# A change to a kernel

A Trainium2 kernel in Tile. Each change is traced through the code before it is run; then its result is given, and at the end why.

## The inputs

From the reference program:

~~~python
D_MODEL = 1024
BATCH = 1
SEQ = 256
DEPTH = 2
HEAD_DIM = 64
D_MIX = D_MODEL
DN_HEADS = 6
DN_WIDTH = DN_HEADS * HEAD_DIM
FX_HEADS = 6
FX_WIDTH = FX_HEADS * HEAD_DIM
POOL_GROUPS = 4
POOL_WIDTH = D_MIX - DN_WIDTH - FX_WIDTH
POOL_GROUP_DIM = POOL_WIDTH // POOL_GROUPS
POOL_WINDOWS = (2, 4, 8, 16)
CONV_WIDTH = 4
DN_CHUNK = 64
FX_BLOCK = 128
D_FF = 2816
N_EXPERTS = 8
TOP_K = 2
D_FF_EXPERT = 1536
N_DENSE = (DEPTH + 1) // 2
N_MOE = DEPTH // 2
EPS = 1e-6
N_IN = 4 * DN_WIDTH + 2 * DN_HEADS + 3 * FX_WIDTH + FX_HEADS + POOL_WIDTH
kernel_name = 'hybrid_deltanet_fox_pool_moe'
F32 = jnp.float32
_drawn_inputs = setup_inputs
def setup_inputs(seed: int = 0) -> dict:
    key = jax.random.key(seed)
    ks = list(jax.random.split(key, 32))
    counter = [0]
    def nk():
        counter[0] += 1
        return ks[counter[0] - 1]
    def nrm(shape, scale):
        return scale * jax.random.normal(nk(), shape, F32)
    def gain(shape):
        return 1.0 + nrm(shape, 0.05)
    L = DEPTH
    x = nrm((BATCH, SEQ, D_MODEL), 1.0)
    norm1 = gain((L, D_MODEL))
    w_in = nrm((L, D_MODEL, N_IN), D_MODEL ** -0.5)
    dn_conv = nrm((L, CONV_WIDTH, 3 * DN_WIDTH), CONV_WIDTH ** -0.5)
    dn_a_log = jnp.log(jax.random.uniform(nk(), (L, DN_HEADS), F32, 1.0, 16.0))
    dt0 = jnp.exp(jax.random.uniform(nk(), (L, DN_HEADS), F32, math.log(1e-3), math.log(1e-1)))
    dn_dt_bias = dt0 + jnp.log(-jnp.expm1(-dt0))
    dn_onorm = gain((L, HEAD_DIM))
    fx_qnorm = gain((L, HEAD_DIM))
    fx_knorm = gain((L, HEAD_DIM))
    fx_f_bias = 2.0 + nrm((L, FX_HEADS), 0.5)
    pool_w = nrm((L, POOL_GROUPS, POOL_GROUP_DIM, POOL_GROUP_DIM), POOL_GROUP_DIM ** -0.5)
    pool_scale = 1.0 + nrm((L, POOL_WIDTH), 0.1)
    w_out = nrm((L, D_MIX, D_MODEL), 0.5 * D_MIX ** -0.5)
    norm2 = gain((L, D_MODEL))
    ffn_gate = nrm((N_DENSE, D_MODEL, D_FF), D_MODEL ** -0.5)
    ffn_up = nrm((N_DENSE, D_MODEL, D_FF), D_MODEL ** -0.5)
    ffn_down = nrm((N_DENSE, D_FF, D_MODEL), 0.5 * D_FF ** -0.5)
    router = nrm((N_MOE, D_MODEL, N_EXPERTS), D_MODEL ** -0.5)
    moe_gate = nrm((N_MOE, N_EXPERTS, D_MODEL, D_FF_EXPERT), D_MODEL ** -0.5)
    moe_up = nrm((N_MOE, N_EXPERTS, D_MODEL, D_FF_EXPERT), D_MODEL ** -0.5)
    moe_down = nrm((N_MOE, N_EXPERTS, D_FF_EXPERT, D_MODEL), 0.5 * D_FF_EXPERT ** -0.5)
    return {'x': x, 'norm1': norm1, 'w_in': w_in, 'dn_conv': dn_conv, 'dn_a_log': dn_a_log,
            'dn_dt_bias': dn_dt_bias, 'dn_onorm': dn_onorm, 'fx_qnorm': fx_qnorm, 'fx_knorm': fx_knorm,
            'fx_f_bias': fx_f_bias, 'pool_w': pool_w, 'pool_scale': pool_scale, 'w_out': w_out,
            'norm2': norm2, 'ffn_gate': ffn_gate, 'ffn_up': ffn_up, 'ffn_down': ffn_down,
            'router': router, 'moe_gate': moe_gate, 'moe_up': moe_up, 'moe_down': moe_down}
def setup_inputs(seed=0):
    import zlib
    import numpy as np
    out = dict(_drawn_inputs(seed))
    spreads = {}
    factors = {'fx_qnorm': 3.781, 'fx_knorm': 3.669}
    for name, (base, spread) in spreads.items():
        noise = np.random.default_rng([zlib.crc32(name.encode()), seed]).standard_normal(out[name].shape)
        drawn = base * np.exp(spread * noise) if base else spread * noise
        out[name] = __import__('jax').numpy.asarray(drawn.astype(out[name].dtype))
    for name, factor in factors.items():
        out[name] = (out[name] * factor).astype(out[name].dtype)
    return out
~~~

## The kernel

This version passes the check below. Parts that the changes do not touch are left out, as marked.

~~~python
from contextlib import ExitStack
import numpy as np
import concourse.bacc as bacc
import concourse.bass as bass
import concourse.tile as tile
from concourse import mybir
from concourse.bass_utils import run_bass_kernel_spmd
F32 = mybir.dt.float32
F32R = mybir.dt.float32r
BF16 = mybir.dt.bfloat16
I32 = mybir.dt.int32
AF = mybir.ActivationFunctionType
ALU = mybir.AluOpType
AX = mybir.AxisListType
PSUM = bass.MemoryType.PSUM
D = 1024
T = 256
NH = 6
HD = 64
W = NH * HD
CONV = 4
FF = 2816
NF = FF // 128
NE = 8
FE = 1536
NFC = 4
NL = 5
EPS = 1e-6
NEG = -1e30
LN_EXP = "natural_log_exp_and_others"
GROUPS = [("zabf", 402, False), ("k", 384, True), ("v", 384, True), ("q", 384, True),
          ("fv", 384, False), ("fk", 384, True), ("fq", 384, True), ("p", 256, True)]
GOFF, GCOLS = {}, {}
_o = 0
# ... lines 35 to 37 left out
PIECE = 1152
AHEAD = 2000
RING = 6
BANKS = {"mix0": {"A": 3, "D": 3, "F": 2}, "mix1": {"A": 3, "D": 3, "F": 2},
         "dense": {"A": 4, "D": 2, "F": 2}, "all": {"A": 2, "D": 4, "F": 2}}
OUT_ORDER = (3, 4, 5, 6, 7, 0, 1, 2)
def k_cuts(n):
    step = PIECE // n
    return [(a, min(8, a + step)) for a in range(0, 8, step)]
class Cols:
    def __init__(self):
        self.parts, self.at, self.n = [], {}, 0
    def add(self, name, a):
        a = np.asarray(a, np.float32).reshape(128, -1)
        self.at[name] = (self.n, a.shape[1])
        self.parts.append(a)
        self.n += a.shape[1]
    def array(self):
        return np.ascontiguousarray(np.concatenate(self.parts, axis=1))
def shape_constants():
# ... lines 58 to 69 left out
    c.add("U64", (p[:, None] % 64) <= i64[None, :])
    c.add("mD", np.where((p[:, None] % 64) <= i64[None, :], 0.0, NEG))
    c.add("mC", np.where(p[None, :] <= p[:, None], 0.0, NEG))
    c.add("chunk", np.stack([p < 64, p >= 64], 1))
    c.add("half", np.stack([(p % 64) < 32, (p % 64) >= 32], 1))
    i32 = np.arange(32)
    c.add("join", ((p[:, None] % 32) < 16) & (i32[None, :] >= 16))
    c.add("eps", np.full((128, 1), EPS))
    t1 = np.arange(1, 17)
    for m, (w0, w1) in enumerate(((2, 4), (8, 16))):
        w = np.where(p < 64, w0, w1)
        c.add(f"rw{m}", 1.0 / w[:, None])
        c.add(f"rc{m}", 1.0 / np.minimum(t1[None, :], w[:, None]))
    r = Cols()
    e = np.arange(8)
    r.add("fold", (p[:, None] < 16) & (p[:, None] % 8 == e[None, :]))
    r.add("tok", np.stack([p + 1, p + 129], 1))
    r.add("iota", np.broadcast_to(np.arange(256.0), (128, 256)))
    r.add("lt", np.broadcast_to((e[None, :] < e[:, None]).reshape(1, 64), (128, 64)))
    r.add("room", np.broadcast_to(np.where(e < NL, 0.0, 64.0), (128, 8)))
    return c, r
def parameters(a, layer):
    c = Cols()
    rows = lambda v: np.broadcast_to(np.asarray(v)[None, :], (128, len(v)))
    two = lambda v: np.tile(np.asarray(v), 2)[:, None]
    c.add("conv", a["dn_conv"][layer].reshape(CONV, 9, 128).transpose(2, 1, 0))
    c.add("on", two(a["dn_onorm"][layer]))
    c.add("qg", two(a["fx_qnorm"][layer]))
    c.add("kg", two(a["fx_knorm"][layer]))
    c.add("ps", a["pool_scale"][layer].reshape(2, 128).T)
    c.add("dt", rows(a["dn_dt_bias"][layer]))
    c.add("al", rows(a["dn_a_log"][layer]))
    c.add("fb", rows(a["fx_f_bias"][layer]))
    pw = np.zeros((128, 2, 128), np.float32)
    for g in range(4):
        r = (g % 2) * 64
        pw[r:r + 64, g // 2, r:r + 64] = a["pool_w"][layer][g]
    c.add("pw", pw)
    return c
PAR_AT = {}
def pack(inputs):
    a = {k: np.asarray(v) for k, v in inputs.items()}
    L = a["w_in"].shape[0]
# ... lines 113 to 147 left out
ORDER = ("x", "gains", "cst", "rcst", "par0", "par1", "win", "wout", "ffn", "moe")
class Kernel:
    def __init__(self, ctx, tc, aps, out, dbg=None):
        self.tc, self.nc, self.d, self.out = tc, tc.nc, aps, out
        self.dbg = dbg
        pool = lambda n, b, **k: ctx.enter_context(tc.tile_pool(name=n, bufs=b, **k))
        self.cp = pool("const", 1)
        self.rp = pool("ring", RING)
        self.sp = pool("split", 4)
        self.big = pool("big", 2)
        self.sm = pool("small", 2)
        self.loads = self.more = 0
        self.guard = None
        self.phase_insts = []
    def dep(self, inst, on):
        self.tc.add_manual_dep(inst.ins, on.ins.name, mybir.DependencyInfo(
            mybir.DependencyClass.NoSync, mybir.DependencyReason.DATA), reason="issue order")
    def tables(self, name):
        g = self.nc.scalar.preload_act_table_set(name)
        for i in self.phase_insts:
            self.dep(g, i)
        if self.guard is not None:
            self.dep(g, self.guard)
        self.guard, self.phase_insts = g, []
    def act(self, out, in_, func, **k):
        i = self.nc.scalar.activation(out, in_, func, **k)
        if func not in (AF.Copy, AF.Square, AF.Identity):
            self.dep(i, self.guard)
            self.phase_insts.append(i)
        return i
    def c(self, name, r=slice(None)):
        o, n = PAR_AT["cst"][name]
        return self.cst[r, o:o + n]
    def rc(self, name):
        o, n = PAR_AT["rcst"][name]
        return self.rcst[:, o:o + n]
    def p(self, name, r=slice(None)):
        o, n = PAR_AT[self.layer][name]
        return self.par[self.layer][r, o:o + n]
    def copy(self, out, in_, scale=1.0):
        return self.nc.scalar.activation(out, in_, AF.Copy, scale=scale)
    def tt(self, out, a, b, op):
        return self.nc.vector.tensor_tensor(out, a, b, op=op)
    def mm(self, out, l, r, start=True, stop=True):
        self.nc.tensor.matmul(out, l, r, start=start, stop=stop)
    def mm3(self, out, lh, ll, rh, rl, start, stop):
        self.mm(out, lh, rh, start, False)
        self.mm(out, lh, rl, False, False)
        self.mm(out, ll, rh, False, stop)
    def ps(self, tag, name):
        return self.pp.tile([128, 512], F32, tag=tag, name=name, bufs=self.banks[tag])
    def psA(self, name):
        return self.ps("A", name)
    def psD(self, name):
        return self.ps("D", name)
    def psF(self, name):
        return self.ps("F", name)
    def dump(self, name, ap):
        if self.dbg and name in self.dbg:
            self.nc.sync.dma_start(self.dbg[name], ap)
    def load(self, ap, n):
        self.loads += 1
        if self.more and self.loads % (RING + self.more) >= RING:
            raw = self.wk.tile([128, PIECE], F32, tag="raw2", name="raw", bufs=self.more)
        else:
            raw = self.rp.tile([128, PIECE], F32, tag="raw", name="raw")
        self.nc.sync.dma_start(raw[:, :n], ap)
        return raw
    def whole(self, ap):
        n = ap.shape[1]
        with self.tc.high_priority(offset=AHEAD):
            return self.load(ap, n)[:, :n]
    def piece(self, ap):
        n = ap.shape[1]
        with self.tc.high_priority(offset=AHEAD):
            src = self.load(ap, n)[:, :n]
            hi = self.sp.tile([128, PIECE], F32R, tag="whi", name="whi")
            lo = self.sp.tile([128, PIECE], F32R, tag="wlo", name="wlo")
            parts = self.hi_lo(hi[:, :n], lo[:, :n], src)
        self.pieces += 1
        if 1 < self.pieces < 6:
            for i, last in zip(parts, self.split_h):
                self.dep(i, last)
        return hi, lo
    def hi_lo(self, hi, lo, src, scale=None):
        if scale is None:
            return self.copy(hi, src), self.tt(lo, src, hi.bitcast(F32), ALU.subtract)
        else:
            self.copy(hi, src, scale)
            self.nc.vector.scalar_tensor_tensor(lo, src, scale, hi.bitcast(F32), op0=ALU.mult, op1=ALU.subtract)
    def setup(self):
        nc, cp = self.nc, self.cp
        n = self.d["cst"].shape[1]
        self.cst = cp.tile([128, n], F32, name="cst")
        self.xs = [cp.tile([128, D], F32, name=f"xs{t}") for t in range(2)]
        self.par = [cp.tile([128, self.d[f"par{l}"].shape[1]], F32, name=f"par{l}t") for l in range(2)]
# ... lines 244 to 251 left out
        self.identb = cp.tile([128, 128], BF16, name="identb")
        nc.vector.tensor_copy(self.identb, self.ident)
        self.mD = cp.tile([128, 64], BF16, name="mDb")
        nc.vector.tensor_copy(self.mD, self.c("mD"))
        self.mC = cp.tile([128, 128], BF16, name="mCb")
        nc.vector.tensor_copy(self.mC, self.c("mC"))
    def rsqrt(self, out, v, n):
        nc = self.nc
        self.act(out, v, AF.Ln)
        self.act(out, out, AF.Exp, scale=-0.5)
        t = self.sm.tile([128, 16], F32, tag="nt", name="nt")[:, :n]
        self.tt(t, v, out, ALU.mult)
        self.tt(t, t, out, ALU.mult)
        nc.vector.tensor_scalar(t, t, -0.5, 1.5, op0=ALU.mult, op1=ALU.add)
        self.tt(out, out, t, ALU.mult)
    def gain(self, i):
        g = self.cp.tile([128, D], F32, tag="gain", name="gain", bufs=1)
        (self.nc.gpsimd if i else self.nc.sync).dma_start(g, self.d["gains"][i:i + 1].to_broadcast([128, D]))
        self.gains = g
    def norm(self, along=True):
# ... lines 272 to 274 left out
        hi = self.big.tile([128, 8, T], F32R, tag="Thi", name="hThi")
        lo = self.big.tile([128, 8, T], F32R, tag="Tlo", name="hTlo")
        for t in range(2):
            tk = slice(t * 128, t * 128 + 128)
            x = self.wk.tile([128, D], F32, tag="t4", name=f"xn{t}", bufs=self.n4)
# ... lines 280 to 287 left out
        ss = self.sm.tile([128, 4], F32, tag="ss", name="ss")
        junk = self.wk.tile([128, D], F32, tag="t4", name="junk", bufs=self.n4)
# ... lines 290 to 293 left out
        v = self.sm.tile([128, 2], F32, tag="nv", name="nv")
        nc.vector.tensor_scalar(v, ss[:, 0:2], 1.0 / D, EPS, op0=ALU.mult, op1=ALU.add)
        nc.vector.scalar_tensor_tensor(v, ss[:, 2:4], 1.0 / D, v, op0=ALU.mult, op1=ALU.add)
        self.r = self.sm.tile([128, 2], F32, tag="nr", name="nr")
        self.rsqrt(self.r, v, 2)
        if along:
            dr = self.wk.tile([128, 2, 128], F32, tag="dg", name="dr", bufs=1)
# ... lines 301 to 304 left out
            self.R = self.wk.tile([128, T], F32, name="R")
            self.copy(self.R, ps[:, :T])
        return xn, hi, lo
    def proj_tokens(self, g, hi, lo):
        n, o = GCOLS[g], GOFF[g]
        ps = [self.psA(f"ps_{g}{t}") for t in range(2)]
        cuts = k_cuts(n)
        ws = [self.piece(self.d["win"][self.layer, :, o + k0 * n:o + k1 * n]) for k0, k1 in cuts]
        for (k0, k1), (wh, wl) in zip(cuts, ws):
            for t in range(2):
                tk = slice(t * 128, t * 128 + 128)
                for k in range(k0, k1):
                    s = slice((k - k0) * n, (k - k0 + 1) * n)
                    self.mm3(ps[t][:, :n], hi[:, k, tk], lo[:, k, tk], wh[:, s], wl[:, s], k == 0, k == 7)
        return ps
    def proj_channels(self, g, hi, lo):
        for m in range(GCOLS[g] // 128):
            o = GOFF[g] + m * 1024
            wh, wl = self.piece(self.d["win"][self.layer, :, o:o + 1024])
            ps = self.psA(f"ps_{g}{m}")
            for k in range(8):
                s = slice(k * 128, k * 128 + 128)
                self.mm3(ps[:, :T], wh[:, s], wl[:, s], hi[:, k], lo[:, k], k == 0, k == 7)
            yield m, ps
    def gates(self, ps):
        nc, sm, wk = self.nc, self.sm, self.wk
        gp = nc.gpsimd.tensor_tensor
        gps = nc.gpsimd.tensor_scalar
        abf = sm.tile([128, 2, 18], F32, name="abf")
        for t in range(2):
            self.copy(abf[:, t], ps[t][:, 384:402], self.r[:, t:t + 1])
        zz = sm.tile([128, 2, 12], F32, name="zz")
# ... lines 337 to 340 left out
        y = sm.tile([128, 2, 12], F32, name="spy")
        self.act(y, zz, AF.Abs)
        self.act(y, y, AF.Exp, scale=-1.0)
        ln = sm.tile([128, 2, 12], F32, name="spl")
        self.act(ln, y, AF.Ln, bias=1.0)
        iu = sm.tile([128, 2, 12], F32, name="spi")
        self.act(iu, ln, AF.Exp, scale=-1.0)
        um = sm.tile([128, 2, 12], F32, name="spm")
# ... lines 349 to 352 left out
        sp = sm.tile([128, 2, 12], F32, name="sp")
        gps(sp, zz, 0.0, None, op0=ALU.max)
        gp(sp, sp, ln, op=ALU.add)
        ea = sm.tile([128, 6], F32, name="ea")
        self.act(ea, self.p("al"), AF.Exp)
        gps(ea, ea, -1.0, None, op0=ALU.mult)
        g = sm.tile([128, 2, 6], F32, name="g")
        gp(g, sp[:, :, 0:6], ea[:, None, :].to_broadcast([128, 2, 6]), op=ALU.mult)
        beta = sm.tile([128, 2, 6], F32, name="beta")
# ... lines 362 to 365 left out
        ps = self.psD("ps_G")
# ... lines 367 to 374 left out
        gs = sm.tile([128, 60], F32, name="gs")
        self.copy(gs, ps[:, 0:60])
        G = gs[:, 0:12]
        self.ncum = gs[:, 48:60]
        eG = sm.tile([128, 12], F32, name="eG")
        self.act(eG, G, AF.Exp)
        gd = sm.tile([128, 12], F32, name="gd")
        self.act(gd, gs[:, 12:24], AF.Exp)
        gp(gd, gd, beta.rearrange("p t h -> p (t h)"), op=ALU.mult)
        el = sm.tile([128, 2, 2, 3, 2], F32, name="el")
        self.act(el.rearrange("p c t a b -> p (c t a b)"), gs[:, 24:48], AF.Exp)
        el2 = sm.tile([128, 2, 2, 3], F32, name="el2")
# ... lines 387 to 391 left out
    def decays(self):
        nc, wk = self.nc, self.wk
        gf, beta, G = self.g, self.beta, self.G
        rG = wk.tile([128, 12, 64], F32, tag="s0", name="rG", bufs=1)
        self.tt(rG, gf[:, :, None].to_broadcast([128, 12, 64]), self.c("U64")[:, None, :].to_broadcast([128, 12, 64]), ALU.mult)
        E = wk.tile([128, 12, 64], F32, tag="s1", name="E", bufs=1)
# ... lines 398 to 406 left out
    def scaled(self, ps):
        x = self.wk.tile([128, T], F32, tag="px", name="px", bufs=2)
        self.tt(x, ps[:, :T], self.R, ALU.mult)
        return x
    def conv(self, g, m, ps, dest):
# ... lines 412 to 414 left out
        acc = self.wk.tile([128, T], F32, tag="cacc", name="cacc", bufs=4)
# ... lines 416 to 421 left out
        for j in range(1, 4):
# ... lines 423 to 425 left out
            else:
                last = self.wk.tile([128, T], F32, tag="cacc", name="last", bufs=4)
# ... lines 428 to 430 left out
    def silu(self, dest, x, eng):
        n = x.shape[-1]
        e = self.wk.tile([128, n], F32, tag="px" if n == T else "Pf", name="sig", bufs=2)
        self.act(e, x, AF.Exp, scale=-1.0)
        self.act(e, e, AF.Ln, bias=1.0)
        self.act(e, e, AF.Exp, scale=-1.0)
        eng.tensor_tensor(dest, x, e, op=ALU.mult)
    def rnorm(self, src, scale, tag, ps=None):
        sq = self.wk.tile([128, T], F32, tag="sq" + tag, name="sq", bufs=2)
        self.nc.scalar.activation(sq, src, AF.Square)
        if ps is None:
            ps = self.ps(tag, "ps_ss" + tag)
        self.mm(ps[:, :T], self.c("bd"), sq)
        r = self.wk.tile([128, T], F32, tag="rn" + tag, name="rn" + tag, bufs=2)
        self.act(r, ps[:, :T], AF.Ln, scale=scale, bias=self.c("eps"))
        self.act(r, r, AF.Exp, scale=-0.5)
        return r
    def delta_keys(self, kq):
        nc, wk = self.nc, self.wk
# ... lines 450 to 452 left out
        B = wk.tile([128, 12, 64], F32, tag="s2", name="B", bufs=1)
        self.gram(kq, 0, B, "D")
        h0, h1 = self.c("half")[:, 0:1], self.c("half")[:, 1:2]
        Bc = wk.tile([128, 1056], F32, tag="t4", name="Bc", bufs=self.n4)
        nc.gpsimd.memset(Bc, 0.0)
        U1 = wk.tile([128, 1056], F32, tag="t4", name="U1", bufs=self.n4)
# ... lines 459 to 464 left out
        N1 = wk.tile([128, 1056], F32, tag="t4", name="N1", bufs=self.n4)
# ... lines 466 to 468 left out
        for j in range(15):
            tmp = wk.tile([128, 128], F32, tag="tmp", name="tmp", bufs=2)
# ... lines 471 to 475 left out
        self.No = wk.tile([128, 12, 32], F32, tag="d1", name="No", bufs=6)
# ... lines 477 to 479 left out
        for t in range(2):
            x = wk.tile([128, 6, 64], F32, tag="d1", name=f"eGx{t}", bufs=6)
            self.copy(x, self.eG[:, t * 6:t * 6 + 6, None].to_broadcast([128, 6, 64]))
            ex.append(x)
        eGb = wk.tile([128, 3, T], F32, tag="s0", name="eGb", bufs=1)
# ... lines 485 to 490 left out
        self.kg = wk.tile([128, 3, T], F32, tag="s3", name="kg", bufs=1)
        self.tt(self.kg, kq[:, :, 0], self.eGb, ALU.mult)
        self.Kd = []
        for t in range(2):
# ... lines 495 to 497 left out
            kd = wk.tile([128, 6, 64], F32, tag="d1", name=f"Kd{t}", bufs=6)
# ... lines 499 to 502 left out
    def gram(self, kq, s, dest, tag):
        for t in range(2):
            for h2 in range(2):
                ps = self.ps(tag, "ps_KK")
                r = slice(h2 * 64, h2 * 64 + 64)
                for m in range(3):
                    for c in range(2):
                        n = slice((2 * t + c) * 64, (2 * t + c) * 64 + 64)
                        self.mm(ps[c * 64:c * 64 + 64, m * 64:m * 64 + 64], kq[r, m, 0, n], kq[r, m, s, n])
                e = slice(t * 6 + h2, t * 6 + 6, 2)
                self.tt(dest[:, e], ps[:, :192].rearrange("p (m i) -> p m i", m=3), self.E[:, e], ALU.mult)
    def delta_values(self, kq, vv):
        nc, wk = self.nc, self.wk
        self.V = []
        for t in range(2):
# ... lines 518 to 520 left out
            v = wk.tile([128, 6, 64], F32, tag="v1", name=f"V{t}", bufs=4)
            self.copy(v.rearrange("p h d -> p (h d)"), ps[:, :W])
            self.V.append(v)
        self.qd = wk.tile([128, 3, T], F32, tag="s5", name="qd", bufs=1)
        ps = self.psF("ps_sq")
        for m in range(3):
            sq = wk.tile([128, T], F32, tag="sqD", name="sq", bufs=2)
# ... lines 528 to 531 left out
        self.qn = self.sm.tile([128, 12], F32, name="qn")
        nc.vector.tensor_scalar(self.qn, ps[:, :12], HD * EPS, HD * EPS * EPS, op0=ALU.mult, op1=ALU.add)
        self.P = wk.tile([128, 12, 64], F32, tag="s6", name="P", bufs=1)
        self.gram(kq, 1, self.P, "F")
    def delta_solve(self):
        nc, wk = self.nc, self.wk
        B, U1 = self.B, self.U1
        h0, h1 = self.c("half")[:, 0:1], self.c("half")[:, 1:2]
        W2 = wk.tile([128, 1056], F32, tag="t4", name="W2", bufs=self.n4)
        nc.vector.transpose(W2[:, :1024].rearrange("p (a b) -> p a b", a=32), U1[:, :1024].rearrange("p (i r) -> p r i", r=32))
        W1 = wk.tile([128, 1056], F32, tag="t4", name="W1", bufs=self.n4)
# ... lines 543 to 546 left out
        ps = self.psD("ps_j1")
# ... lines 548 to 550 left out
        gj = wk.tile([128, 12, 32], F32, tag="d1", name="gj", bufs=6)
        self.copy(gj.rearrange("p m r -> p (m r)"), ps[:, :W])
        U32 = wk.tile([128, 12, 32], F32, tag="d1", name="U32", bufs=6)
        UT = wk.tile([128, 12, 32], F32, tag="d1", name="UT", bufs=6)
        ps = self.psD("ps_j3")
# ... lines 556 to 559 left out
        ps = self.psD("ps_j2")
# ... lines 561 to 564 left out
        U = wk.tile([128, 12, 64], F32, tag="s4", name="U", bufs=1)
        for a, h in ((0, h0), (32, h1)):
            nc.gpsimd.tensor_scalar(U[:, :, a:a + 32], U32, h, None, op0=ALU.mult)
        ps = self.psD("ps_l1")
        gt = wk.tile([128, 12, 32], F32, tag="d1", name="gt", bufs=6)
# ... lines 570 to 576 left out
        ps = self.psD("ps_l2")
# ... lines 578 to 585 left out
    def delta_scan(self, zs, ohi, olo):
        nc, wk = self.nc, self.wk
        St = []
        for i in range(2):
            x = wk.tile([128, 3, 128], F32, tag="S", name=f"S{i}", bufs=2)
            nc.gpsimd.memset(x, 0.0)
            St.append(x)
        S = None
        vt = po = None
        done = []
        def output(t, po):
            sq = wk.tile([128, 6, 64], F32, tag="d1", name="osq", bufs=6)
            nc.scalar.activation(sq.rearrange("p h d -> p (h d)"), po[:, :W], AF.Square)
            v = self.sm.tile([128, 6], F32, tag="ov", name="ov")
            nc.vector.tensor_reduce(v, sq, axis=AX.X, op=ALU.add)
            nc.vector.scalar_tensor_tensor(v, v, 1.0 / HD, self.qn[:, t * 6:t * 6 + 6], op0=ALU.mult, op1=ALU.add)
            rs = self.sm.tile([128, 6], F32, tag="ors", name="ors")
            self.rsqrt(rs, v, 6)
            og = wk.tile([128, 6, 64], F32, tag="d1", name="og", bufs=6)
# ... lines 605 to 611 left out
        for n in range(4):
# ... lines 613 to 615 left out
            if c == 0:
                po = self.psD("ps_o")
                vt = wk.tile([128, 6, 64], F32, tag="d1", name="vt", bufs=6)
# ... lines 619 to 647 left out
            if n < 3:
                S = S2
# ... lines 650 to 652 left out
    def log_decays(self, fk):
        for hs in ((0, 1), (2,)):
            ps = self.psF("ps_c")
            for h2, r in ((0, 64), (1, 0)):
                for i, hp in enumerate(hs):
                    for t in range(2):
                        o = i * T + t * 128
                        j = t * 6 + 2 * hp + h2
                        self.mm(ps[r:r + 1, o:o + 128], self.ncum[:, j:j + 1], self.ident)
                n = len(hs)
                self.copy(fk[h2][r:r + 1, hs[0]:hs[0] + n].rearrange("p m t -> p (m t)"), ps[r:r + 1, :n * T])
    def attention(self, fv, fk, fq, ohi, olo):
        nc, wk = self.nc, self.wk
        for h in range(6):
# ... lines 667 to 674 left out
            mx = self.sm.tile([128, 2], F32, tag="mx", name="mx")
# ... lines 676 to 680 left out
            P = wk.tile([128, 384], F32, tag="Pf", name="Pf", bufs=2)
            sm = self.sm.tile([128, 2], F32, tag="sums", name="sums")
# ... lines 683 to 690 left out
            PT = wk.tile([128, 384], F32, tag="f1", name="PT", bufs=4)
# ... lines 692 to 699 left out
    def pooling(self, m, ps, ohi, olo):
        nc, wk = self.nc, self.wk
        tiles = []
        for i in range(2):
            x = wk.tile([128, 16 + T], F32, tag="cacc", name=f"pool{i}", bufs=4)
            nc.gpsimd.memset(x[:, :16], 0.0)
            tiles.append(x)
        x = wk.tile([128, 16 + T], F32, tag="cacc", name="poolx", bufs=4)
# ... lines 708 to 717 left out
        y = wk.tile([128, T], F32, tag="cacc", name="pooly", bufs=4)
# ... lines 719 to 724 left out
    def mixer(self, layer):
        nc, wk = self.nc, self.wk
# ... lines 727 to 731 left out
        fkB, fqB = [wk.tile([128, 3, T], F32, name=n) for n in ("fk1", "fq1")]
# ... lines 733 to 735 left out
        ohi = self.big.tile([128, 8, T], F32R, tag="Thi", name="ohi")
        olo = self.big.tile([128, 8, T], F32R, tag="Tlo", name="olo")
        pz = self.proj_tokens("zabf", hi, lo)
        zs = []
        for t in range(2):
            z = wk.tile([128, W], F32, tag="v1", name=f"zs{t}", bufs=4)
# ... lines 742 to 745 left out
        kq = wk.tile([128, 3, 2, T], F32, tag="kq", name="kq")
        for m, ps in self.proj_channels("k", hi, lo):
# ... lines 748 to 753 left out
        vv = wk.tile([128, 3, T], F32, tag="s5", name="vv", bufs=1)
        fv = []
        qg = self.sm.tile([128, 1], F32, tag="qg", name="qg")
# ... lines 757 to 764 left out
        fk = [wk.tile([128, 3, T], F32, tag="s0", name="fk0", bufs=1), fkB]
        fq = [wk.tile([128, 3, T], F32, tag="s1", name="fq0", bufs=1), fqB]
        nc.gpsimd.memset(fq[0][64:65], 1.0)
        self.log_decays(fk)
        for t, ps in enumerate(self.proj_tokens("fv", hi, lo)):
            v = wk.tile([128, W], F32, tag="f1", name=f"fv{t}", bufs=4)
# ... lines 771 to 780 left out
        for m, ps in self.proj_channels("p", hi, lo):
            self.pooling(m, ps, ohi, olo)
        po = [self.ps("AAAF"[i], f"ps_out{i}") for i in range(4)]
        def rows(i, k, t, e, w):
            tk = slice(t * 128, t * 128 + 128)
            es = slice(e * 512, e * 512 + 512)
            self.mm3(po[t * 2 + e], ohi[:, k, tk], olo[:, k, tk], w[0][:, es], w[1][:, es], i == 0, i == 7)
# ... lines 788 to 800 left out
    def dense(self):
# ... lines 802 to 809 left out
        def rows(f, t, e, h1, h2, w):
            tk, es = slice(t * 128, t * 128 + 128), slice(e * 512, e * 512 + 512)
            self.mm3(po[t * 2 + e], h1[:, tk], h2[:, tk], w[0][:, es], w[1][:, es], f == 1, f == NF)
        for f in range(NF + 1):
            cur = None
            if f < NF:
# ... lines 816 to 822 left out
                sg = self.wk.tile([128, T], F32, tag="sg", name="sg", bufs=2)
                self.tt(sg, ps[:, :T], self.R, ALU.mult)
                self.act(sg, sg, AF.Silu)
                hh = self.wk.tile([128, T], F32, tag="hh", name="hh", bufs=2)
                self.tt(hh, ps[:, T:], sg, ALU.mult)
                h1 = self.wk.tile([128, T], F32R, tag="fhi", name="fhi", bufs=3)
                h2 = self.wk.tile([128, T], F32R, tag="flo", name="flo", bufs=3)
# ... lines 830 to 844 left out
    def route(self, hi, lo):
        nc, sm, cp = self.nc, self.wk, self.wk
        ro = self.rc("ro")
        self.Ub = cp.tile([128, 128], BF16, name="Ub")
        nc.vector.tensor_copy(self.Ub, self.c("U"))
        self.onesb = cp.tile([128, 128], BF16, name="onesb")
        nc.vector.tensor_copy(self.onesb, self.c("ones"))
        rw = sm.tile([128, 8, 32], F32R, name="rw", bufs=1)
        nc.gpsimd.memset(rw.bitcast(F32), 0.0)
        self.hi_lo(rw[:, :, 0:8], rw[:, :, 8:16], ro.rearrange("p (k e) -> p k e", e=NE))
        ps = self.psA("ps_ro")
# ... lines 856 to 858 left out
        rt = sm.tile([32, T], F32, name="rt", bufs=1)
        self.copy(rt, ps[:32, :T])
        ps = self.psA("ps_lg")
        for t in range(2):
            self.mm(ps[:, t * 8:t * 8 + 8], rt[:, t * 128:t * 128 + 128], self.rc("fold")[:32])
        lg = sm.tile([128, 2, NE], F32, name="lg", bufs=1)
        self.tt(lg, ps[:, :16].rearrange("p (t e) -> p t e", t=2), self.r[:, :, None].to_broadcast([128, 2, NE]), ALU.mult)
        mx = sm.tile([128, 2], F32, name="rmx", bufs=1)
        nc.vector.tensor_reduce(mx, lg, axis=AX.X, op=ALU.max, negate=True)
        pr = sm.tile([128, 2, NE], F32, name="pr", bufs=1)
        su = sm.tile([128, 2], F32, name="rsu", bufs=1)
# ... lines 870 to 875 left out
        c1 = sm.tile([128, 2, NE, NE], F32, name="c1", bufs=1)
        c2 = sm.tile([128, 2, NE, NE], F32, name="c2", bufs=1)
# ... lines 878 to 882 left out
        rank = sm.tile([128, 2, NE], F32, name="rank", bufs=1)
        nc.vector.tensor_reduce(rank, c1, axis=AX.X, op=ALU.add)
        sel = sm.tile([128, 2, NE], BF16, name="sel", bufs=1)
        nc.vector.tensor_scalar(sel, rank, 1.5, None, op0=ALU.is_lt)
        ps = self.psA("ps_pos")
# ... lines 888 to 890 left out
        self.mm(ps[:, 16:24], self.onesb, sel[:, 0], True, False)
        self.mm(ps[:, 16:24], self.onesb, sel[:, 1], False, True)
        pos = cp.tile([128, 2, NE], F32, name="pos")
        self.tt(pos.rearrange("p t e -> p (t e)"), ps[:, :16], sel.rearrange("p t e -> p (t e)"), ALU.mult)
        nc.vector.tensor_scalar(pos, pos, 1.0, None, op0=ALU.subtract)
        self.pos, self.counts, self.pr, self.sel, self.su = pos, ps, pr, sel, su
    def places(self):
        nc, wk = self.nc, self.wk
        cnt = wk.tile([128, NE], F32, name="cnt", bufs=1)
        nc.vector.tensor_copy(cnt, self.counts[:, 16:24])
        key = wk.tile([128, NE], F32, name="key", bufs=1)
        nc.vector.tensor_copy(key, cnt)
        nc.vector.memset(key[:, 0:1], 2.0 * T)
        mine = key[:, :, None].to_broadcast([128, NE, NE])
        others = key[:, None, :].to_broadcast([128, NE, NE])
        c1 = wk.tile([128, NE, NE], F32, name="k1", bufs=1)
        c2 = wk.tile([128, NE, NE], F32, name="k2", bufs=1)
        self.tt(c2, others, mine, ALU.is_equal)
        self.tt(c1, others, mine, ALU.is_gt)
        self.tt(c2, c2, self.rc("lt").rearrange("p (a b) -> p a b", b=NE), ALU.mult)
        self.tt(c1, c1, c2, ALU.add)
        place = wk.tile([128, NE], F32, name="place", bufs=1)
        nc.vector.tensor_reduce(place, c1, axis=AX.X, op=ALU.add)
        at = wk.tile([128, NE, NE], F32, name="at", bufs=1)
        self.tt(at, place[:, None, :].to_broadcast([128, NE, NE]),
                self.rc("iota")[:, :NE, None].to_broadcast([128, NE, NE]), ALU.is_equal)
        def moved(name, v):
            o = wk.tile([128, NE], F32, name=name, bufs=1)
            self.tt(c1, at, v[:, None, :].to_broadcast([128, NE, NE]), ALU.mult)
            nc.vector.tensor_reduce(o, c1, axis=AX.X, op=ALU.add)
            return o
        order = wk.tile([128, NE], I32, name="order", bufs=1)
        nc.vector.tensor_copy(order, moved("orderf", self.rc("iota")[:, :NE]))
        with self.tc.high_priority(offset=2 * AHEAD):
            _, regs = nc.values_load_multi_w_load_instructions(order[0:1, 1:NE], engines=[mybir.EngineType.SP], min_val=0, max_val=NE - 1)
        self.order = [0, *regs]
        by = wk.tile([128, 2, NE], F32, name="posp", bufs=1)
        gp = wk.tile([128, 2, NE], F32, name="gatep", bufs=1)
        c4 = wk.tile([128, 2, NE, NE], F32, name="c1", bufs=1)
        for o, v in ((by, self.pos), (gp, self.gate)):
            self.tt(c4, at[:, None].to_broadcast([128, 2, NE, NE]), v[:, :, None, :].to_broadcast([128, 2, NE, NE]), ALU.mult)
            nc.vector.tensor_reduce(o, c4, axis=AX.X, op=ALU.add)
        self.pos, self.gate = by, gp
        full = moved("full", cnt)
        self.tt(full, full, self.rc("room"), ALU.add)
        most = wk.tile([128, 1], F32, name="most", bufs=1)
        nc.vector.tensor_reduce(most, full, axis=AX.X, op=ALU.max)
        mosti = wk.tile([128, 1], I32, name="mosti")
        nc.vector.tensor_copy(mosti, most)
        self.most = mosti
    def gates_of_experts(self):
        nc = self.nc
        pr, sel, su = self.pr, self.sel, self.su
        gate = self.wk.tile([128, 2, NE], F32, name="gate")
        self.tt(gate, pr, sel, ALU.mult)
        nc.vector.tensor_reduce(su, gate, axis=AX.X, op=ALU.add)
        nc.vector.reciprocal(su, su)
        self.tt(gate, gate, su[:, :, None].to_broadcast([128, 2, NE]), ALU.mult)
        self.gate = gate
    def slots(self, P):
        nc = self.nc
        ps = self.psF("ps_slot")
        gt = self.wk.tile([128, 2, NE, 3], F32, name="gt2", bufs=1)
        r = self.r[:, :, None].to_broadcast([128, 2, NE])
        self.tt(gt[:, :, :, 0], self.gate, r, ALU.mult)
        nc.vector.tensor_copy(gt[:, :, :, 2], r)
        nc.vector.tensor_copy(gt[:, :, :, 1], self.rc("tok")[:, :, None].to_broadcast([128, 2, NE]))
        for e in range(NE):
            for t in range(2):
                self.mm(ps[:, 3 * e:3 * e + 3], P[t][:, e].bitcast(F32), gt[:, t, e], t == 0, t == 1)
        sl = self.wk.tile([128, NE, 3], F32, name="slot", bufs=1)
        nc.vector.tensor_copy(sl.rearrange("p e s -> p (e s)"), ps[:, :24])
        tk = self.wk.tile([128, NE], F32, name="slott", bufs=1)
        nc.vector.tensor_scalar(tk, sl[:, :, 1], 1.0, None, op0=ALU.subtract)
        return sl, tk
    def experts(self, over, xh, xl):
        nc, wk = self.nc, self.wk
        nl = NE if over else NL
        groups = ((0, 2), (2, 4), (4, 6), (6, 8)) if over else ((0, 1), (1, 3), (3, NL), (NL, NE))
        P = [wk.tile([128, NE, 128], F32R, tag="t4", name=f"disp{t}", bufs=self.n4) for t in range(2)]
        def fill(pos, a, b, w):
            for t in range(2):
                self.tt(P[t][:, a:b].rearrange("p e (i c) -> p e i c", c=w),
                        self.rc("iota")[:, None, None, :w].to_broadcast([128, b - a, 128 // w, w]),
                        pos[:, t, a:b, None, None].to_broadcast([128, b - a, 128 // w, w]), ALU.is_equal)
        def gather(a, b):
            n, small = b - a, a >= nl
            w = 64 * n if small else 128 * n
            g = [self.big.tile([128, 4 if small else 8, n, 128], F32R, tag=x, name="g" + x) for x in ("Thi", "Tlo")]
            kk = min(4, 512 // w)
            for k in range(0, 8, kk):
                for j, src in enumerate((xh, xl)):
                    ps = self.psF("ps_ga")
                    for i in range(kk):
                        ks = slice((k + i) * 128, (k + i + 1) * 128)
                        for t in range(2):
                            p = P[t][:, a:b, :64] if small else P[t][:, a:b]
                            self.mm(ps[:, i * w:i * w + w], src[t][:, ks], p, t == 0, t == 1)
                    if small:
                        to = g[k // 4][:, k % 4:k % 4 + kk, :, j * 64:j * 64 + 64]
                    else:
                        to = g[j][:, k:k + kk]
                    got = ps[:, :kk * w].rearrange("p (k e c) -> p k e c", k=kk, e=n)
                    if a == 0 and j == 1:
                        nc.vector.tensor_copy(to, got)
                    else:
                        self.copy(to, got)
            return g
        def gate_up(p, fc, g, e):
            small = p >= nl
            pgu = []
            for s in range(2):
                ps = self.psD("ps_e")
                for k0, k1 in k_cuts(384):
                    w = self.weights(p, fc, s, k0 * 384, k1 * 384)
                    if small and k1 == 8:
                        w = self.whole(w)
                        for k in range(k0, k1):
                            c = slice((k - k0) * 384, (k - k0 + 1) * 384)
                            self.mm(ps[:, :384], g[k // 4][:, k % 4, e].bitcast(F32), w[:, c], False, k == 7)
                        continue
                    wh, wl = self.piece(w)
                    for k in range(k0, k1):
                        c = slice((k - k0) * 384, (k - k0 + 1) * 384)
                        if small:
                            x = g[k // 4][:, k % 4, e]
                            self.mm(ps[:, :384], x, wh[:, c], k == 0, False)
                            self.mm(ps[:, :384], x, wl[:, c], False, k == 7)
                        else:
                            self.mm3(ps[:, :384], g[0][:, k, e], g[1][:, k, e], wh[:, c], wl[:, c], k == 0, k == 7)
                pgu.append(ps)
            r = 64 if small else 128
            sg = wk.tile([128, 384], F32, tag="esg", name="esg", bufs=2)[:r]
            hh = wk.tile([128, 384], F32, tag="ehh", name="ehh", bufs=2)[:r]
            ga, up = pgu[0][:, :384], pgu[1][:, :384]
            if small:
                for x, ps in zip((sg, hh), pgu):
                    self.copy(x, ps[64:, :384])
                    self.tt(x, ps[:64, :384], x, ALU.add)
                ga, up = sg, hh
            self.act(sg, ga, AF.Silu, scale=info[0][:r, p, 2:3])
            self.tt(hh, up, sg, ALU.mult)
            return hh
        def down(p, fc, hh, py):
            small = p >= nl
            r = 64 if small else 128
            ps = self.psF("ps_ht")
            for j in range(3):
                nc.tensor.transpose(ps[:, j * r:j * r + r], hh[:, j * 128:j * 128 + 128], self.ident[:r, :r])
            if small:
                h = wk.tile([128, 3, 2, 64], F32R, tag="ehi", name="ehi", bufs=2)
                h1, h2 = h[:, :, 0], h[:, :, 1]
            else:
                h1 = wk.tile([128, 3, 128], F32R, tag="ehi", name="ehi", bufs=2)
                h2 = wk.tile([128, 3, 128], F32R, tag="elo", name="elo", bufs=2)
            self.hi_lo(h1, h2, ps[:, :3 * r].rearrange("p (j c) -> p j c", j=3))
            for j in range(3):
                wh, wl = self.piece(self.weights(p, fc, 2, j * D, j * D + D))
                for i in range(2):
                    c = slice(i * 512, i * 512 + 512)
                    first, last = fc == 0 and j == 0, fc == NFC - 1 and j == 2
                    if small:
                        x = h[:, j].rearrange("p i c -> p (i c)")
                        self.mm(py[i], x, wh[:, c], first, False)
                        self.mm(py[i], x, wl[:, c], False, last)
                    else:
                        self.mm3(py[i], h1[:, j], h2[:, j], wh[:, c], wl[:, c], first, last)
        def finish(p, py):
            sl, tk = info
            yh = wk.tile([128, D], F32R, tag="t4", name="yh", bufs=self.n4)
            yl = wk.tile([128, D], F32R, tag="t4", name="yl", bufs=self.n4)
            for i in range(2):
                c = slice(i * 512, i * 512 + 512)
                self.hi_lo(yh[:, c], yl[:, c], py[i], sl[:, p, 0:1])
            Q = wk.tile([128, T], F32R, tag="Q", name="Q", bufs=2)
            nc.vector.tensor_scalar(Q, self.rc("iota"), tk[:, p:p + 1], None, op0=ALU.is_equal)
            return yh, yl, Q
        def scatter(parts):
            for t in range(2):
                for i in range(2):
                    c = slice(i * 512, i * 512 + 512)
                    ps = self.psF("ps_sc")
                    n, last = 0, 2 * len(parts) - 1
                    for yh, yl, Q in parts:
                        for y in (yh, yl):
                            self.mm(ps, Q[:, t * 128:t * 128 + 128], y[:, c], n == 0, n == last)
                            n += 1
                    x = self.xs[t][:, c]
                    self.tt(x, x, ps, ALU.add)
        steps = [(p, fc) for p in range(NE) for fc in range(NFC)]
        of = {p: i for i, (a, b) in enumerate(groups) for p in range(a, b)}
        g, prev, parts = {}, None, []
        if over:
            for a, b, n in ((0, NL, 128), (NL, NE, 64)):
                nc.vector.tensor_scalar(self.pos[:, :, a:b], self.pos[:, :, a:b], float(n), None, op0=ALU.subtract)
        for i in range(len(steps) + 1):
            cur = None
            if i < len(steps):
                p, fc = steps[i]
                if i == 0:
                    with self.tc.high_priority(offset=2 * AHEAD):
                        fill(self.pos, *groups[0], 128)
                        g[0] = gather(*groups[0])
                    if not over:
                        self.gates_of_experts()
                        self.places()
                    fill(self.pos, groups[0][1], nl, 128)
                    if nl < NE:
                        fill(self.pos, nl, NE, 64)
                    info = self.slots(P)
                cur = p, fc, gate_up(p, fc, g[of[p]], p - groups[of[p]][0])
            if prev is not None:
                p, fc, hh = prev
                if fc == 0:
                    py = [self.psA(f"ps_y{j}") for j in range(2)]
                down(p, fc, hh, py)
                if fc == NFC - 1:
                    parts.append(finish(p, py))
                    if p % 2 == 1:
                        scatter(parts)
                        parts = []
                elif fc == NFC - 2 and p + 1 < NE and of[p + 1] not in g:
                    g[of[p + 1]] = gather(*groups[of[p + 1]])
            prev = cur
    def weights(self, p, fc, s, a, b):
        e = self.order[p]
        d = self.d["moe"]
        if p == 0:
            return d[0, fc, :, s, a:b]
        return d[bass.ds(e, 1), fc, :, s, a:b].rearrange("o p n -> (o p) n")
    def store(self):
        for t in range(2):
            self.nc.sync.dma_start(self.out[t * 128:(t + 1) * 128], self.xs[t])
    def moe(self):
        nc = self.nc
        self.tables(LN_EXP)
        with self.tc.high_priority(offset=2 * AHEAD):
            self.rcst = self.wk.tile([128, self.d["rcst"].shape[1]], F32, name="rcst")
# ... lines 1129 to 1132 left out
        for t in range(2):
            a = self.wk.tile([128, D], F32R, tag="t4", name=f"xh{t}", bufs=self.n4)
            b = self.wk.tile([128, D], F32R, tag="t4", name=f"xl{t}", bufs=self.n4)
# ... lines 1136 to 1145 left out
def build(tc, aps, out, dbg=None, stop=None):
    with ExitStack() as ctx:
        k = Kernel(ctx, tc, aps, out, dbg)
        k.setup()
        for name, part in (("mix0", lambda: k.mixer(0)), ("dense", k.dense), ("mix1", lambda: k.mixer(1)), ("all", k.moe)):
# ... lines 1151 to 1155 left out
            with tc.tile_pool(name=name, bufs=1) as k.wk, tc.tile_pool(name=name + "_ps", bufs=1, space=PSUM) as k.pp:
# ... lines 1157 to 1162 left out
def kernel(**inputs):
    ins = pack(inputs)
    nc = bacc.Bacc("TRN2", target_bir_lowering=False, num_devices=1)
    aps = {n: nc.dram_tensor(n, ins[n].shape, F32, kind="ExternalInput").ap() for n in ORDER}
    out = nc.dram_tensor("out", (T, D), F32, kind="ExternalOutput").ap()
    with tile.TileContext(nc, schedule_with_timeline_sim=True) as tc:
        build(tc, aps, out)
    nc.finalize()
    res = run_bass_kernel_spmd(nc, [ins], core_ids=[0])
    return res.results[0]["out"].reshape(1, T, D)
~~~

## The check

Each version is built for the chip and then run in the instruction-level simulator with its race detector on. The run must end, and the outputs must be finite and agree with the reference within bounds. A version can fail by a data race, a semaphore race, a deadlock, NaN or inf, wrong values, a read of memory that it has not written, or a refusal by the build. The simulator fills memory that was never written with NaN and refuses most reads of bytes that still belong to an earlier tile. Tile gives a tile its slot at its first write; tiles of one tag take their slots in the order in which the code first writes them, while other ready work may be reordered; a deadlock over slots is found when the kernel is built.

## Change 1, to the kernel above

~~~diff
--- before.py
+++ after.py
@@ -24,7 +24,9 @@
 NE = 8
 FE = 1536
 NFC = 4
-NL = 5
+RANK = (0, 1, 5, 2, 6, 3, 4, 7)
+SMALL = (2, 4, 7)
+GATHERS = ((0, 1), (1, 3), (3, 5), (5, 7), (7, 8))
 EPS = 1e-6
 NEG = -1e30
 LN_EXP = "natural_log_exp_and_others"
@@ -86,7 +88,8 @@
     r.add("tok", np.stack([p + 1, p + 129], 1))
     r.add("iota", np.broadcast_to(np.arange(256.0), (128, 256)))
     r.add("lt", np.broadcast_to((e[None, :] < e[:, None]).reshape(1, 64), (128, 64)))
-    r.add("room", np.broadcast_to(np.where(e < NL, 0.0, 64.0), (128, 8)))
+    r.add("room", np.broadcast_to(np.isin(e, SMALL) * 64.0, (128, 8)))
+    r.add("rank", np.broadcast_to(np.array(RANK), (128, 8)))
     return c, r
 def parameters(a, layer):
     c = Cols()
@@ -909,11 +912,11 @@
         self.tt(c1, others, mine, ALU.is_gt)
         self.tt(c2, c2, self.rc("lt").rearrange("p (a b) -> p a b", b=NE), ALU.mult)
         self.tt(c1, c1, c2, ALU.add)
-        place = wk.tile([128, NE], F32, name="place", bufs=1)
-        nc.vector.tensor_reduce(place, c1, axis=AX.X, op=ALU.add)
+        rank = wk.tile([128, NE], F32, name="rank", bufs=1)
+        nc.vector.tensor_reduce(rank, c1, axis=AX.X, op=ALU.add)
         at = wk.tile([128, NE, NE], F32, name="at", bufs=1)
-        self.tt(at, place[:, None, :].to_broadcast([128, NE, NE]),
-                self.rc("iota")[:, :NE, None].to_broadcast([128, NE, NE]), ALU.is_equal)
+        self.tt(at, rank[:, None, :].to_broadcast([128, NE, NE]),
+                self.rc("rank")[:, :, None].to_broadcast([128, NE, NE]), ALU.is_equal)
         def moved(name, v):
             o = wk.tile([128, NE], F32, name=name, bufs=1)
             self.tt(c1, at, v[:, None, :].to_broadcast([128, NE, NE]), ALU.mult)
@@ -965,18 +968,19 @@
         return sl, tk
     def experts(self, over, xh, xl):
         nc, wk = self.nc, self.wk
-        nl = NE if over else NL
-        groups = ((0, 2), (2, 4), (4, 6), (6, 8)) if over else ((0, 1), (1, 3), (3, NL), (NL, NE))
+        small_ones = () if over else SMALL
+        groups = ((0, 2), (2, 4), (4, 6), (6, 8)) if over else GATHERS
         P = [wk.tile([128, NE, 128], F32R, tag="t4", name=f"disp{t}", bufs=self.n4) for t in range(2)]
-        def fill(pos, a, b, w):
+        def fill(places, w):
+            n = len(range(NE)[places])
             for t in range(2):
-                self.tt(P[t][:, a:b].rearrange("p e (i c) -> p e i c", c=w),
-                        self.rc("iota")[:, None, None, :w].to_broadcast([128, b - a, 128 // w, w]),
-                        pos[:, t, a:b, None, None].to_broadcast([128, b - a, 128 // w, w]), ALU.is_equal)
+                self.tt(P[t][:, places, :w], self.rc("iota")[:, None, :w].to_broadcast([128, n, w]),
+                        self.pos[:, t, places, None].to_broadcast([128, n, w]), ALU.is_equal)
         def gather(a, b):
-            n, small = b - a, a >= nl
-            w = 64 * n if small else 128 * n
-            g = [self.big.tile([128, 4 if small else 8, n, 128], F32R, tag=x, name="g" + x) for x in ("Thi", "Tlo")]
+            n, small = b - a, b - 1 in small_ones
+            g = [self.big.tile([128, 8, n, 128], F32R, tag=x, name="g" + x) for x in ("Thi", "Tlo")]
+            w = 128 * n - 64 * small
+            full = 128 * (n - small)
             kk = min(4, 512 // w)
             for k in range(0, 8, kk):
                 for j, src in enumerate((xh, xl)):
@@ -984,20 +988,20 @@
                     for i in range(kk):
                         ks = slice((k + i) * 128, (k + i + 1) * 128)
                         for t in range(2):
-                            p = P[t][:, a:b, :64] if small else P[t][:, a:b]
+                            p = P[t][:, a:b].rearrange("p e c -> p (e c)")[:, :w]
                             self.mm(ps[:, i * w:i * w + w], src[t][:, ks], p, t == 0, t == 1)
+                    got = ps[:, :kk * w].rearrange("p (k c) -> p k c", k=kk)
+                    if full:
+                        to = g[j][:, k:k + kk, :n - small].rearrange("p k e c -> p k (e c)")
+                        if a == 0 and j == 1:
+                            nc.vector.tensor_copy(to, got[:, :, :full])
+                        else:
+                            self.copy(to, got[:, :, :full])
                     if small:
-                        to = g[k // 4][:, k % 4:k % 4 + kk, :, j * 64:j * 64 + 64]
-                    else:
-                        to = g[j][:, k:k + kk]
-                    got = ps[:, :kk * w].rearrange("p (k e c) -> p k e c", k=kk, e=n)
-                    if a == 0 and j == 1:
-                        nc.vector.tensor_copy(to, got)
-                    else:
-                        self.copy(to, got)
+                        self.copy(g[0][:, k:k + kk, n - 1, j * 64:j * 64 + 64], got[:, :, full:])
             return g
         def gate_up(p, fc, g, e):
-            small = p >= nl
+            small = p in small_ones
             pgu = []
             for s in range(2):
                 ps = self.psD("ps_e")
@@ -1007,13 +1011,13 @@
                         w = self.whole(w)
                         for k in range(k0, k1):
                             c = slice((k - k0) * 384, (k - k0 + 1) * 384)
-                            self.mm(ps[:, :384], g[k // 4][:, k % 4, e].bitcast(F32), w[:, c], False, k == 7)
+                            self.mm(ps[:, :384], g[0][:, k, e].bitcast(F32), w[:, c], False, k == 7)
                         continue
                     wh, wl = self.piece(w)
                     for k in range(k0, k1):
                         c = slice((k - k0) * 384, (k - k0 + 1) * 384)
                         if small:
-                            x = g[k // 4][:, k % 4, e]
+                            x = g[0][:, k, e]
                             self.mm(ps[:, :384], x, wh[:, c], k == 0, False)
                             self.mm(ps[:, :384], x, wl[:, c], False, k == 7)
                         else:
@@ -1032,7 +1036,7 @@
             self.tt(hh, up, sg, ALU.mult)
             return hh
         def down(p, fc, hh, py):
-            small = p >= nl
+            small = p in small_ones
             r = 64 if small else 128
             ps = self.psF("ps_ht")
             for j in range(3):
@@ -1081,22 +1085,26 @@
         of = {p: i for i, (a, b) in enumerate(groups) for p in range(a, b)}
         g, prev, parts = {}, None, []
         if over:
-            for a, b, n in ((0, NL, 128), (NL, NE, 64)):
-                nc.vector.tensor_scalar(self.pos[:, :, a:b], self.pos[:, :, a:b], float(n), None, op0=ALU.subtract)
+            gone = wk.tile([128, NE], F32, name="gone", bufs=1)
+            nc.vector.tensor_scalar(gone, self.rc("room"), -1.0, 128.0, op0=ALU.mult, op1=ALU.add)
+            self.tt(self.pos, self.pos, gone[:, None].to_broadcast([128, 2, NE]), ALU.subtract)
         for i in range(len(steps) + 1):
             cur = None
             if i < len(steps):
                 p, fc = steps[i]
                 if i == 0:
                     with self.tc.high_priority(offset=2 * AHEAD):
-                        fill(self.pos, *groups[0], 128)
+                        fill(slice(*groups[0]), 128)
                         g[0] = gather(*groups[0])
-                    if not over:
+                    if over:
+                        fill(slice(2, NE), 128)
+                    else:
                         self.gates_of_experts()
                         self.places()
-                    fill(self.pos, groups[0][1], nl, 128)
-                    if nl < NE:
-                        fill(self.pos, nl, NE, 64)
+                        fill(slice(1, 6, 2), 128)
+                        fill(slice(6, 7), 128)
+                        fill(slice(2, 5, 2), 64)
+                        fill(slice(7, 8), 64)
                     info = self.slots(P)
                 cur = p, fc, gate_up(p, fc, g[of[p]], p - groups[of[p]][0])
             if prev is not None:
~~~

### Trace

1. The diff, in order.
   - Constants: `NL` goes; `RANK`, `SMALL`, `GATHERS` come.
   - `shape_constants`: `room` is recomputed and `rank` (8 columns) is added to `rcst`.
   - `places`: `place` becomes a tile named `rank`, compared against `rc("rank")`.
   - `experts`: `fill` takes a slice and a width, and writes `P[t][:, places, :w]`, tag `t4`.
   - `gather`: tiles are [128, 8, n, 128] under `Thi`/`Tlo`, and the last place of a group may be small. It uses the F banks.
   - `gate_up`, `down`: `small` is set membership, and small operands come from `g[0][:, k, e]`.
   - Over setup: a tile `gone` replaces the two subtractions. The fills of step 0 are split by stride.

2. The order of places. `at[p, e]` is 1 where the rank of expert e equals `RANK[p]`. RANK is (0,1,5,2,6,3,4,7), a permutation of 0..7, so each place gets one expert. Place 0 has rank 0, and `key[:, 0:1]` of 512 gives expert 0 rank 0, which agrees with `self.order = [0, *regs]` and the direct load for `p == 0`. SMALL = (2,4,7) carries ranks 5, 6, 7, the same experts as places 5..7 before. `room` is 64 at those places, so `most` tests the same condition. This closes on the permutation.

3. The tile name `rank`. Does it clash with `rank` of `route`, since both come from `self.wk` with `bufs=1`? They share one slot of 64 bytes. The last printed read of the route tile is the `is_lt` into `sel`, and the saved names are pos, ps, pr, sel and su. `places` writes its tile later in code order, so the release is reachable. `sel` precedes everything in `places`, and no cycle appears. Lines 888 to 890 are left out, but they stand before `places` too.

4. Operands of the new comparison and of `gone`. `rc("rank")` is in `rcst`, as `room` is, and reaches SBUF by the same load (part of `moe` is left out). Both inputs are float SBUF tensors starting at partition 0. `gone` = 128 - room gives 128 at full places and 64 at small ones. It is written before the subtraction, and an unselected -1 stays negative.

5. `gather`, run by hand.
   - Group (0,1): small is False, w = 128, full = 128, kk = 4, so 512 columns fill one bank.
   - Group (1,3): b - 1 = 2 is small, w = 256 - 64 = 192, full = 128, kk = 2, so 384 columns. The moving operand is `P[t][:, 1:3]` flattened, first 192: all of place 1 and columns 0..63 of place 2.
   - Group (3,5): the same widths with places 3 and 4.
   - Group (5,7): 6 is not small, w = 256, kk = 2, so 512 columns.
   - Group (7,8): w = 64, full = 0, kk = 4, so 256 columns.
   Each column range finishes its t = 0, 1 pair before the next range starts. The Trainium skill's PSUM page says a starting matmul clears bits and not data over the bank, so finished ranges keep their values.

6. Who writes what `gate_up` reads? For place 2, e = 1 in group (1,3): `g[0][:, k, 1, 0:64]` is written with j = 0 and 64:128 with j = 1, for all k, so all 128 columns exist. Place 7 uses `g[0][:, k, 0]` the same way. `g[1]` of group (7,8) is never written or read, since `full` is 0; a slot is given only at a first write, so it holds none. `g[1][..., 1, :]` of groups (1,3) and (3,5) is unwritten, and only `mm3` on places 1 and 3 reads `g[1]`, at e = 0. This closes.

7. Slots of `Thi`/`Tlo`: [8, 2, 128] floats are 8192 bytes, equal to [8, 256]. Group k+1 is gathered when `prev` is (last place of group k, fc 2), one group beside the current one, for two buffers. For p = 0 that is i = 3, and `g[1]` is first needed at i = 4. For p = 6 it is group (7,8), whose predecessors (1,3) and (3,5) are finished with. No wait on itself appears.

8. `fill`, run by hand when `over` is false. The first call covers place 0, columns 0..127. `slice(1, 6, 2)` gives 1, 3, 5 with n = 3 and w = 128, and `slice(6, 7)` gives 6. `slice(2, 5, 2)` gives 2, 4 with w = 64, and `slice(7, 8)` gives 7 with w = 64. All eight places are touched, but places 2, 4, 7 only in columns 0..63. The old form wrote `p e (i c) -> p e i c` with c = 64 and 128 // w = 2, so both halves of the 128 columns.

9. Does anything read columns 64..127 of places 2, 4, 7? `gather` stops at w, as step 5 shows. `slots` does not: for every e in `range(NE)` it issues `self.mm(ps[:, 3 * e:3 * e + 3], P[t][:, e].bitcast(F32), gt[:, t, e], ...)`, and `P[t][:, e]` is all 128 columns as the stationary operand. The diff leaves `slots` alone. For e = 2, t = 0 the operand is columns 256..383 of `disp0`; 256..319 were written and 320..383 were not.

10. Could another line write those bytes? `P` is local to `experts`, allocated there with tag `t4`, and its only writer is `fill`. `info = self.slots(P)` follows the four fills directly in the printed code. No memset is there, and the over branch, where `slice(2, NE)` with 128 fills everything, is a different call with its own tiles. The bytes are 64 * 4 = 256 per partition in each of six places of the two tiles. They are either never written or left from an earlier user of the pool's memory, such as a norm tile of tag `t4`.

11. Does the unwritten half matter? Yes: rows 64..127 of `sl` and `tk` for a small place feed `finish`, which scales all of `py[i]` by `sl[:, p, 0:1]` and builds `Q` from all rows of `tk`. Rows 64..127 of `py` are the products of the low halves. The read is real and its result is used, but the refusal comes earlier, at the first matmul with e = 2.

12. The over branch: `fill(slice(0,2), 128)` then `slice(2, 8)` cover all places, and `small_ones` is empty, giving w = 256 and kk = 2 for each pair. It is complete and does not alter step 9.

13. Weighing. The remapping, the mixed gathers, the operand layout and the over arithmetic hold. The one fault is certain on every schedule and every input: `slots` reads columns 64..127 of `disp0`/`disp1` at places 2, 4, 7, which nothing writes in those tiles. NaN or wrong values would come only after that read were allowed. The forecast is a refused read of memory not written by the tile.

Verdict before the run: it reads memory that it has not written, or goes out of bounds (chance of passing: 3 in 100).

### Result

The version read memory that it had not written, or went out of bounds.

~~~text
RuntimeError: Attempt to read data for sbuf tensor disp0_6175 (id: 908) accessed memory that's potentially conflicting with
  - fq1_4145 (line 735, 
~~~

## Trying a fix

Steps 8 to 11 hold: the message, cut after `line 735`, names `disp0`, whose columns 64..127 at places 2, 4, 7 only `slots` reads, over bytes once of `fq1`. `fill` must write token numbers there for the low-half rows, so both halves need the same mask.

~~~diff
--- before.py
+++ after.py
@@ -975,6 +975,7 @@
             n = len(range(NE)[places])
             for t in range(2):
-                self.tt(P[t][:, places, :w], self.rc("iota")[:, None, :w].to_broadcast([128, n, w]),
-                        self.pos[:, t, places, None].to_broadcast([128, n, w]), ALU.is_equal)
+                self.tt(P[t][:, places].rearrange("p e (i c) -> p e i c", c=w),
+                        self.rc("iota")[:, None, None, :w].to_broadcast([128, n, 128 // w, w]),
+                        self.pos[:, t, places, None, None].to_broadcast([128, n, 128 // w, w]), ALU.is_equal)
         def gather(a, b):
             n, small = b - a, b - 1 in small_ones
~~~

With w = 64 the pattern is [128, n, 2, 64], so places 2, 4 and 7 get two equal masks and every column `slots` reads is written. The gathers still take only 64 columns. No tile grows. The new risk is the split of a strided slice, with three free dimensions as other instructions here have. A second fault in the mixed gathers could now show, but their widths and operands check out by hand, so a pass is likely. Chance of passing: 91 in 100.

The patched version passed the check.

The run confirms that writing both halves satisfies the check; the patched version was not run on a chip. This is a cure, for `slots` now reads defined columns, and it keeps the new order and mixed gathers. It gives up only the narrower write. The cause's "`fill` must write token numbers there" is false: `fill` writes the 0/1 result of `ALU.is_equal`, and `slots` forms the token numbers from it. No other printed place needs mending.

## Why change 1 failed

The deciding rule comes from the check: most reads of bytes that the tile has not written, and that still belong to an earlier tile, are refused, here that of the matmul in `slots`. Before the change the repeat of `128 // w` in `fill` protected `slots`, since a width of 64 still filled all 128 columns.

By the code a chip would be harmed too: stale stationary columns give wrong scales and token rows, and `scatter` adds the result into `self.xs` (not run).

The trace in hindsight. The forecast was right, and step 9 decided it. Step 8 had already found the two halves of the old form. Recounted: three places in two tiles make six, 64 * 4 is 256 bytes, and group (1,3) has w = 192. Of the two possibilities left open in step 10, the message settles for bytes of an earlier tile, one of the mixer's pool, where the step offered a norm tile as an example. The patched version touches only `fill`, so its pass also bears out the permutation, the mixed gathers and the operand layout as far as the check exercises them. Step 4 rested in part on the left-out load of `rcst`.

To carry over. When a fill is narrowed to the width one consumer reads, check every other reader of the tile at its full width, here `slots` beside `gather`, and whether the dropped repeat carried values that a later step uses.
